# A change to a kernel

A Trainium2 kernel in raw Bass. Each change is traced through the code before it is run; then its result is given, and at the end why.

## The inputs

From the reference program:

~~~python
D_MODEL = 1024
BATCH = 1
SEQ = 512
DEPTH = 1
N_META = 16
EPS = 1e-6
POOL_WINDOWS = (2, 4, 8, 16)
N_POOL_GROUPS = 4
D_POOL = D_MODEL // 2
POOL_GROUP = D_POOL // N_POOL_GROUPS
N_HEADS = 8
D_LAT = D_MODEL // 8
N_IDX_HEADS = 8
D_IDX = 32
INDEX_SCALE = (N_IDX_HEADS ** -0.5) * (D_IDX ** -0.5)
ATTN_SCALE = D_LAT ** -0.5
Q_BLOCK = 128
TOP_K_MAX = 256
D_CONV = D_MODEL // 2
CONV_WIDTH = 3
N_BRANCH = 3
D_FF = -(-8 * D_MODEL // (3 * 256)) * 256
SPLITS = (D_POOL, N_HEADS * D_LAT, D_LAT, N_IDX_HEADS * D_IDX, D_IDX,
          N_IDX_HEADS, D_CONV, D_CONV, D_CONV, N_BRANCH * D_MODEL)
N_IN = sum(SPLITS)
PLE_DIM = 256
HEAD_DIM = 64
FOX_HEADS = 8
SB_HEADS = 8
FOX_WIDTH = FOX_HEADS * HEAD_DIM
SB_WIDTH = SB_HEADS * HEAD_DIM
D_FF_2 = 2816
FORGET_BIAS_INIT = 2.0
IN_SIZES = (FOX_WIDTH, FOX_WIDTH, FOX_WIDTH, FOX_HEADS, SB_WIDTH, SB_WIDTH, SB_WIDTH, D_MODEL, D_MODEL)
IN_WIDTH = 3 * FOX_WIDTH + FOX_HEADS + 3 * SB_WIDTH + 2 * D_MODEL
def setup_inputs(seed=0):
    out = dict(first_inputs(seed))
    for name, value in second_inputs(seed + 1).items():
        if name != "x":
            out[name + "_2"] = value
    return out
def setup_inputs(seed=0):
    import zlib
    import numpy as np
    out = dict(_drawn_inputs(seed))
    spreads = {}
    factors = {'b_gate': 8.0,
     'kv_norm_g': 3.856,
     'ffn1_norm_2': 2.801,
     'forget_bias_2': 45.992,
     'q_norm_2': 8.0,
     'k_norm_2': 8.0,
     'ffn2_norm_2': 3.363,
     'ple_norm_2': 54.576}
    for name, (base, spread) in spreads.items():
        noise = np.random.default_rng([zlib.crc32(name.encode()), seed]).standard_normal(out[name].shape)
        drawn = base * np.exp(spread * noise) if base else spread * noise
        out[name] = __import__('jax').numpy.asarray(drawn.astype(out[name].dtype))
    for name, factor in factors.items():
        out[name] = (out[name] * factor).astype(out[name].dtype)
    return out
~~~

## The kernel

This version passes the check below. Parts that the changes do not touch are left out, as marked.

~~~python
from contextlib import ExitStack
import concourse.bass as bass
from concourse import mybir
F32 = mybir.dt.float32
F32R = mybir.dt.float32r
ACT = mybir.ActivationFunctionType
ALU = mybir.AluOpType
AX = mybir.AxisListType
P = 128
D = 1024
DK = D // P
T = 512
META = 16
TM = T + META
HALF = TM // 2
QB = T // P
# ... lines 17 to 19 left out
HEADS = 8
D_LAT = 128
ATTN_SCALE = D_LAT ** -0.5
D_IDX = 32
# ... lines 24 to 27 left out
HEAD_DIM = 64
DOWN_K = (8, 8, 6)
NEG = -1.0e30
SEL_LO = 32
UNITS = 4
# ... lines 33 to 35 left out
KW = D_IDX + HEADS
S_FQ, S_FK, S_FV, S_FL, S_SQ, S_SK, S_SV, S_GF, S_GS = 0, 512, 1024, 1536, 1544, 2056, 2568, 3080, 4104
C_LAT, C_QI, C_Q, C_U, C_CC, C_CU, C_CB, C_AC, C_B, C_O = 0, 1, 2, 6, 8, 10, 12, 14, 26, 34
# ... lines 39 to 41 left out
C_PG, C_PP, N_CHUNKS = 169, 173, 174
V_N1, V_N2, V_FIN, V_F1, V_MX, V_F2, V_PL, V_BG, V_PS, V_CW, V_KV, V_QN, V_KN, V_ROWS, V_FP = (
    0, 8, 16, 24, 32, 40, 48, 56, 80, 84, 96, 97, 98, 99, 99)
SB_STEPS, _n = [], 0
for _third in range(48):
# ... lines 47 to 52 stand in the diff
    return t[:, n, :] if isinstance(n, int) else t[:, bass.ds(n, 1), :].rearrange("p o t -> p (o t)")
def col(t, n):
    return t[:, n:n + 1] if isinstance(n, int) else t[:, bass.ds(n, 1)]
def build(nc, I, out):
    with ExitStack() as ctx:
        def sb(name, shape, dt=F32):
            return ctx.enter_context(nc.sbuf_tensor(name, shape, dt))
        def sem(name):
            return ctx.enter_context(nc.semaphore(name))
        hT = sb("hT", [P, DK, TM])
        xh = sb("xh", [P, DK, TM], F32R)
        xl = sb("xl", [P, DK, TM], F32R)
# ... lines 65 to 68 left out
        rt = sb("rt", [P, TM])
        sq = sb("sq", [P, TM])
        ssum = sb("ssum", [P, TM])
        vec = sb("vec", [P, V_ROWS + DK])
        ident = sb("ident", [P, P])
        identr = sb("identr", [P, P], F32R)
        ones = sb("ones", [P, P])
# ... lines 76 to 80 left out
        eps = sb("eps", [P, 1])
        wi = sb("wi", [P, QB, HEADS])
# ... lines 83 to 91 left out
        def at(name, off, shape, dt=F32):
            n = 1
            for s in shape[1:]:
                n *= s
            assert off + n <= arena_cols, name
            return nc.alloc_sbuf_tensor_at(name, shape, dt, offset=start + 4 * off)
# ... lines 98 to 104 left out
        cT = at("cT", 0, [P, TM])
        ctok = at("ctok", 528, [P, QB + 1, P])
        qT = at("qT", 1168, [P, HEADS, T])
        ath = at("ath", 1168, [P, HEADS, T], F32R)
        sc = at("sc", 5264, [P, QB, TM])
        ah = at("ah", 7376, [P, 4, T], F32R)
        al = at("al", 9424, [P, 4, T], F32R)
        coh = at("coh", 11472, [P, 4, T], F32R)
# ... lines 113 to 119 stand in the diff
        u = at("u", 19760, [P, 4, TM])
        pooled = at("pooled", 15568, [P, 4, T])
        win = at("win", 17616, [P, 2, TM])
        cc = at("cc", 18672, [P, 4, TM])
        cv = at("cv", 20784, [P, TM])
# ... lines 125 to 165 left out
        ps = ctx.enter_context(nc.psum_tensor("ps", [P, 8, 512], F32))
        raw_in = [sem("raw_in0"), sem("raw_in1")]
        raw_taken = sem("raw_taken")
        w_hi = sem("w_hi")
        w_lo = sem("w_lo")
        tile_done = sem("tile_done")
        acc_free = sem("acc_free")
        consts, ones_done = sem("consts"), sem("ones_done")
        x_in, vec_in, misc_in = sem("x_in"), sem("vec_in"), sem("misc_in")
        x_turned, x_copied, vec_turned, vec_done = sem("x_turned"), sem("x_copied"), sem("vec_turned"), sem("vec_done")
        sq_done, ssum_done, xh_done, x_split = sem("sq_done"), sem("ssum_done"), sem("xh_done"), sem("x_split")
# ... lines 177 to 183 stand in the diff
        pooled_done, mix_done, ah_done, a_split = sem("pooled_done"), sem("mix_done"), sem("ah_done"), sem("a_split")
        co_done, coh_done, co_split = sem("co_done"), sem("coh_done"), sem("co_split")
        sig_done, mul_done, m_done, mh_done, m_split = (
            sem("sig_done"), sem("mul_done"), sem("m_done"), sem("mh_done"), sem("m_split"))
        silu_done, h_done, h_hi, h_split = sem("silu_done"), sem("h_done"), sem("h_hi"), sem("h_split")
        xn_done, gain_done = sem("xn_done"), sem("gain_done")
        sq2_done, ssum2_done, ms2_done, rt2_done = sem("sq2_done"), sem("ssum2_done"), sem("ms2_done"), sem("rt2_done")
        att = {k: {n: sem(f"{k}_{n}") for n in (
            "lg_ready", "mx_done", "lg_read", "exp_done", "p_ready", "pt_ready", "pt_copy_a", "pt_copy_d", "pv_ready", "hi_done",
            "y_split")} for k in ("dsa", "fox", "sb")}
        hq_done, hq_ss, hq_rt, hq_out = sem("hq_done"), sem("hq_ss"), sem("hq_rt"), sem("hq_out")
        rtok_turned, rtok_done = sem("rtok_turned"), sem("rtok_done")
        fz_done, ft_done, f_done, f_hi, f_lo, sel_done = (
            sem("fz_done"), sem("ft_done"), sem("f_done"), sem("f_hi"), sem("f_lo"), sem("sel_done"))
        z_capped, sp_done = sem("z_capped"), sem("sp_done")
        p_in, p_turned, p_copied, ph_done, p_split = (
            sem("p_in"), sem("p_turned"), sem("p_copied"), sem("ph_done"), sem("p_split"))
        o_done, o_turned, o_copied, o_out = sem("o_done"), sem("o_turned"), sem("o_copied"), sem("o_out")
        def bank(c, t):
            return 4 * (c % 2) + 2 * t
        def n_cols(c):
            if c == C_LAT:
                return DK * (P + KW)
            if c == C_FL:
                return DK * HEADS
            for d in C_D:
                if d <= c < d + 12 and (c - d) % 3 == 2:
                    return DOWN_K[2] * CW
# ... lines 212 to 217 stand in the diff
        block = ctx.enter_context(nc.Block())
        @block.sync
        def _(sp):
            def slot(c, k, w):
                return raw[:, c % 2, 0:k * w].rearrange("p (k n) -> p k n", k=k)
            def load(c, parts, per=0, i=None):
# ... lines 224 to 226 left out
                for dst, src in parts:
                    sp.dma_start(dst, src).then_inc(raw_in[c % 2], 16)
            def square(c, w, at_col, per=0, i=None):
                s = slot(c, DK, CW)
                sel = slice(at_col, at_col + CW) if isinstance(at_col, int) else bass.ds(sp.snap(at_col), CW)
# ... lines 232 to 236 left out
            def ffn(f, gate, up, down):
                with sp.Fori(0, FK // 2) as i:
# ... lines 239 to 243 left out
                with sp.Fori(0, 2) as i:
                    for j in range(2):
                        sel = bass.ds(sp.snap(i * (2 * CW) + j * CW), CW)
                        for r, kn in enumerate(DOWN_K):
                            c = C_D[f] + 3 * j + r
                            s = slot(c, kn, CW)
                            k0, hk = sum(DOWN_K[:r]), kn // 2
# ... lines 251 to 314 left out
        def _(pool):
            pool.memset(ident[:], 0.0).then_inc(consts, 1)
# ... lines 317 to 321 left out
            pool.affine_select(out=ident[:], in_=ident[:], compare_op=ALU.not_equal, fill=1.0, base=0, **tri).then_inc(consts, 1)
# ... lines 323 to 327 left out
            def low(c, per=0, i=None):
                n = n_cols(c)
                pool.wait_ge(w_hi, lin(c + 1, per, i))
                pool.tensor_tensor(wlo[:, c % 2, 0:n], raw[:, c % 2, 0:n], whi[:, c % 2, 0:n].bitcast(F32),
                                   ALU.subtract).then_inc(w_lo, 1)
            def run(c0, c1, body):
                with pool.Fori(0, (c1 - c0) // body) as i:
                    for j in range(body):
                        low(c0 + j, body, i)
# ... lines 337 to 358 left out
        def _(pe):
# ... lines 360 to 366 left out
            def chunk(c, hi, lo, per=0, i=None, X=None, full=(False, False), widths=(P, P), between=None, steps=None, ready=None):
                s, w = c % 2, sum(widths)
                pe.wait_ge(w_lo, lin(c + 1, per, i))
                for t in range(2):
                    if c >= 2:
                        pe.wait_ge(acc_free, lin(2 * (c - 2) + t + 1, 2 * per, i))
                    b, m, o0 = bank(c, t), widths[t], sum(widths[:t])
                    for k in range(DK):
                        if X is not None:
                            x_ready(X, k, t)
                        if ready is not None and t == 0:
                            pe.wait_ge(m_split, ready + k + 1)
                        w_of = lambda wt: wt[:, s, w * k + o0:w * k + o0 + m]
                        if full[t]:
                            for z in range(2):
                                cs = slice(HALF * z, HALF * z + HALF)
                                mm = passes(ps[0:m, b + z, 0:HALF], s, w_of, hi[:, k, cs], lo[:, k, cs], k == 0, k == DK - 1)
                        else:
                            cs = slice(0, T) if hi.shape[2] == T else slice(META, TM)
# ... lines 386 to 393 stand in the diff
            def norm_sums(S, c):
                pe.wait_ge(ssum_done, 9 * (S + 1))
                if S == 0:
                    for z in range(2):
                        mm = pe.matmul(ps[:, 5 + 2 * z, 0:HALF], ones[:], ssum[:, HALF * z:HALF * z + HALF], start=True, stop=True)
                else:
                    mm = pe.matmul(ps[:, bank(c + 1, 0) + 1, :], ones[:], ssum[:, META:TM], start=True, stop=True)
                if S == 2:
                    pe.wait_ge(ssum2_done, 9)
                    mm = pe.matmul(ps[:, bank(c + 1, 1) + 1, :], ones[:], ssum2, start=True, stop=True)
                mm.then_inc(ss_done, 1)
            def pair(c, hi_a, lo_a, hi_b, lo_b, per, i):
                s = c % 2
                pe.wait_ge(w_lo, lin(c + 1, per, i))
                for t in range(2):
                    pe.wait_ge(acc_free, lin(2 * (c - 2) + t + 1, 2 * per, i))
                    for z, (h, l) in enumerate(((hi_a, lo_a), (hi_b, lo_b))):
                        for k in range(4):
                            o = CW * (4 * z + k) + P * t
                            mm = passes(ps[:, bank(c, t) + z, :], s, lambda wt: wt[:, s, o:o + P],
                                        h[:, k, :], l[:, k, :], k == 0, k == 3)
                    mm.then_inc(tile_done, 1)
            def ffn(f, S, X):
# ... lines 417 to 423 left out
                with pe.Fori(0, 2) as i:
                    for j in range(2):
                        for r, kn in enumerate(DOWN_K):
                            cr, k0 = c + 3 * j + r, sum(DOWN_K[:r])
                            pe.wait_ge(w_lo, lin(cr + 1, 6, i))
                            if j == 0:
                                pe.wait_ge(h_split, FK * f + k0 + kn)
                            for t in range(2):
                                if r == 0:
                                    pe.wait_ge(acc_free, lin(2 * (c - 2 + j) + t + 1, 4 * j + 2 * t + 6, i))
                                for k in range(kn):
                                    o = CW * k + P * t
                                    mm = passes(ps[:, bank(c + j, t), :], cr % 2, lambda wt: wt[:, cr % 2, o:o + P],
                                                fh[:, k0 + k, :], fl[:, k0 + k, :], r == 0 and k == 0, r == 2 and k == kn - 1)
                                mm.then_inc(tile_done, 1)
            pe.wait_ge(consts, 9)
            pe.wait_ge(vec_in, 16 * 15)
            pe.transpose(ps[:, 7, 0:V_ROWS], vt[:], ident[0:V_ROWS, 0:V_ROWS]).then_inc(vec_turned, 1)
            pe.wait_ge(x_in, 32)
            for n in range(DK):
# ... lines 444 to 446 left out
                for q in range(QB):
                    pe.transpose(ps[:, b, P * q:P * q + P], xt[:, q, P * n:P * n + P], ident[:])
                if n == 3:
                    pe.wait_ge(vec_done, 1)
                pe.transpose(ps[:, b + 1, 0:META], mt[:, P * n:P * n + P], ident[0:META, 0:META]).then_inc(x_turned, 1)
# ... lines 452 to 491 stand in the diff
            pe.wait_ge(acc_free, 2 * C_CB)
            for g in range(4):
                pe.wait_ge(pooled_done, g + 1)
                pe.matmul(ps[:, 2 * g + 1, :], pwt[:, g, :], pooled[:, g, :], start=True, stop=True).then_inc(mix_done, 1)
            chunk(C_CB + 1, xh, xl)
            with pe.Fori(0, 2) as i:
                for q in range(2):
                    c = C_AC + 3 * q
                    chunk(c, xh, xl, 6, i)
                    chunk(c + 1, xh, xl, 6, i)
# ... lines 502 to 505 left out
            def attention(A, read, scores, key_tiles, value_piece, bank_left, extra=0):
# ... lines 507 to 510 left out
                def step(n):
                    if n + 2 < QB * HEADS:
                        qk(n + 2)
                    h, q = divmod(n, QB)
                    if n < QB * HEADS:
                        pe.wait_ge(A["p_ready"], n + 1)
                        if n >= 1:
                            pe.wait_ge(A["pt_copy_a"], n)
                            if extra:
                                pe.wait_ge(A["pt_copy_d"], n)
                        key_tiles(n, q).then_inc(A["pt_ready"], 1)
                    if h >= 1:
                        if q == 0:
                            pe.wait_ge(A["pt_copy_a"], n)
                            if extra:
                                pe.wait_ge(A["pt_copy_d"], n)
                            bank_left(h - 1)
                        mm = value_piece(h - 1, q)
                        if q == QB - 1:
                            mm.then_inc(A["pv_ready"], 1)
                return qk, step
            A = att["dsa"]
            pe.wait_ge(acc_free, 2 * C_B)
            def dsa_scores(n):
# ... lines 535 to 537 left out
                mm = pe.matmul(ps[:, b, 0:min(w, 512)], qT[:, h, P * q:P * q + P], cT[:, 0:min(w, 512)], start=True, stop=True)
                if w > 512:
                    mm = pe.matmul(ps[:, b + 1, 0:w - 512], qT[:, h, P * q:P * q + P], cT[:, 512:w], start=True, stop=True)
                return mm
            def dsa_turn(n, q):
                src = pr[:, n % 2]
# ... lines 544 to 546 left out
            def dsa_piece(h, q):
# ... lines 548 to 550 left out
                for j in ((0,), (1,), (2, 3))[q - 1]:
                    mm = pe.matmul(o[:, P * j:T], ctok[:, j, :], p[:, j, P * j:T], start=False, stop=j == QB - 1)
# ... lines 553 to 556 left out
            qk, step = attention(A, "mx_done", dsa_scores, dsa_turn, dsa_piece, dsa_split, extra=1)
# ... lines 558 to 577 left out
            pe.wait_ge(rs_done, 4)
            for q in range(QB):
                mm = pe.transpose(ps[:, 1, P * q:P * q + P], rs[:, META + P * q:META + P * q + P], ident[:])
            mm.then_inc(rtok_turned, 1)
            head_sums(0)
            head_sums(1)
            for n, c in ((2, C_FK), (4, C_FK + 1)):
                chunk(c, xh, xl)
                head_sums(n)
                head_sums(n + 1)
            def tokens(c, steps=None):
                s = c % 2
                pe.wait_ge(w_lo, c + 1)
                for t in range(2):
                    pe.wait_ge(acc_free, 2 * (c - 2) + t + 1)
                    for z in range(2):
                        q = 2 * t + z
                        o = ps[:, bank(c, t), CW * z:CW * z + CW]
                        for k in range(DK):
                            th, tl = (x[:, k, META + P * q:META + P * q + P] for x in (xh, xl))
                            ch, clo = (wt[:, s, CW * k:CW * k + CW] for wt in (whi, wlo))
                            pe.matmul(o, th, ch, start=k == 0, stop=False)
                            pe.matmul(o, th, clo, start=False, stop=False)
                            mm = pe.matmul(o, tl, ch, start=False, stop=k == DK - 1)
# ... lines 602 to 608 stand in the diff
                mm = passes(ps[0:HEADS, bank(C_FL, 0), :], 0, lambda wt: wt[:, C_FL % 2, HEADS * k:HEADS * k + HEADS],
                            xh[:, k, META:TM], xl[:, k, META:TM], k == 0, k == DK - 1)
            mm.then_inc(tile_done, 2)
            head_sums(6)
            head_sums(7)
            tokens(C_FV)
            tokens(C_FV + 1)
            F = att["fox"]
            def row(h):
                return HEAD_DIM * (h % 2)
            def fox_scores(n):
                h, q = divmod(n, QB)
# ... lines 621 to 626 left out
            def turn(n, q):
                for j in range(q + 1):
                    mm = pe.transpose(ps[:, 5, P * j:P * j + P], pu[:, n % UNITS, P * j:P * j + P], ident[:])
                return mm
# ... lines 631 to 641 left out
            qk, step = attention(F, "exp_done", fox_scores, turn, value_piece(vF), pair_split(F))
            pe.wait_ge(hq_out, 8)
            pe.wait_ge(f_lo, 1)
            pe.wait_ge(sel_done, 1)
            pe.wait_ge(rtok_done, 1)
            qk(0)
# ... lines 648 to 654 stand in the diff
                    tokens(c, steps=run)
            B = att["sb"]
            def sb_scores(n):
                h, q = divmod(n, QB)
# ... lines 659 to 663 left out
            qk, step = attention(B, "lg_read", sb_scores, turn, value_piece(vS), pair_split(B))
            pe.wait_ge(acc_free, 2 * C_SV)
            pe.wait_ge(F["exp_done"], QB * HEADS)
            qk(0)
            qk(1)
# ... lines 669 to 677 stand in the diff
                for q in range(2):
                    pair(C_MX + q, yfh, yfl, ysh, ysl, 2, i)
            with pe.Fori(0, 2) as i:
                for j in range(2):
                    chunk(C_O2 + j, m2h, m2l, 2, i, ready=DK)
            ffn(2, 4, 4)
            chunk(C_PG, xh, xl, X=5, between=lambda: norm_sums(5, C_PG))
            chunk(C_PG + 1, xh, xl)
            pe.wait_ge(p_in, 16)
            pe.wait_ge(rs_done, 6)
            for j in range(2):
                for q in range(QB):
                    mm = pe.transpose(ps[:, 1 + 2 * j, P * q:P * q + P], pt[:, q, P * j:P * j + P], ident[:])
                mm.then_inc(p_turned, 1)
            chunk(C_PG + 2, xh, xl)
            chunk(C_PG + 3, xh, xl)
# ... lines 694 to 696 left out
            def turn_back(n):
# ... lines 698 to 700 left out
                for q in range(QB):
                    mm = pe.transpose(ps[:, 2 * (n % 4), P * q:P * q + P], hT[:, n, META + P * q:META + P * q + P], ident[:])
                mm.then_inc(o_turned, 1)
            for n in range(DK):
                if n >= 4:
                    pe.wait_ge(acc_free, 2 * C_PP + n - 3)
                for k in range(2):
                    o = D * k + P * n
                    mm = passes(ps[:, 2 * (n % 4) + 1, :], 0, lambda wt: wt[:, C_PP % 2, o:o + P],
                                pTh[:, k, :], pTl[:, k, :], k == 0, k == 1)
                mm.then_inc(tile_done, 1)
# ... lines 712 to 716 left out
        def _(act):
# ... lines 718 to 727 left out
            def high(c, per=0, i=None):
                n = n_cols(c)
                act.wait_ge(raw_in[c % 2], raw_level(c, per, i))
                if c >= 2:
                    act.wait_ge(tile_done, lin(2 * (c - 1), 2 * per, i))
                act.activation(whi[:, c % 2, 0:n], raw[:, c % 2, 0:n], ACT.Copy).then_inc(w_hi, 1)
            def gained(n, gain, per=0, i=None, lo=META):
                nn = lin(n, per, i)
                act.activation(one(xh, nn)[:, lo:TM], one(hT, nn)[:, lo:TM], ACT.Copy,
                               scale=col(vec, lin(gain + n, per, i))).then_inc(xh_done, 1)
# ... lines 738 to 740 left out
            def square(n, per=0, i=None, lo=META):
                act.activation(sq[:, lo:TM], one(hT, lin(n, per, i))[:, lo:TM], ACT.Square).then_inc(sq_done, 1)
            def feed(S, n, gain, per=0, i=None):
# ... lines 744 to 748 left out
                if S == 2:
                    act.activation(sq2, one(hT, lin(n, per, i))[:, META:TM], ACT.Square,
                                   scale=col(vec, lin(V_FIN + n, per, i))).then_inc(sq2_done, 1)
            def root(S):
                act.wait_ge(ss_done, S + 1)
                if S == 0:
                    act.activation(rt[:, 0:HALF], ps[:, 5, 0:HALF], ACT.Sqrt, bias=eps[:], scale=1.0 / D)
                    act.activation(rt[:, HALF:TM], ps[:, 7, 0:HALF], ACT.Sqrt, bias=eps[:], scale=1.0 / D).then_inc(rt_done, 1)
                else:
                    c = {1: C_F[0], 2: C_F[1], 3: C_FQ, 4: C_F[2], 5: C_PG}[S]
                    act.activation(rt[:, META:TM], ps[:, bank(c + 1, 0) + 1, :], ACT.Sqrt,
                                   bias=eps[:], scale=1.0 / D).then_inc(rt_done, 1)
            def ffn(f, S, gain):
                c = C_F[f]
                def up(c, n, per=0, i=None):
# ... lines 764 to 767 left out
                    act.activation(one(fh, lin(n, per, i)), tmp[:, 3, :], ACT.Copy).then_inc(h_hi, 1)
                root(S)
                if f == 1:
                    act.wait_ge(ms2_done, 1)
                    act.activation(rt[:, META:TM], ssum2, ACT.Sqrt, bias=eps[:], scale=1.0 / D).then_inc(rt2_done, 1)
# ... lines 773 to 785 left out
            def project(c, S, gain):
                with act.Fori(0, 2) as i:
                    for j in range(2):
# ... lines 789 to 792 left out
                        high(c + j + 2, 2, i)
            act.wait_ge(vec_turned, 1)
            act.activation(vec[:, 0:V_ROWS], ps[:, 7, 0:V_ROWS], ACT.Copy).then_inc(vec_done, 1)
            act.wait_ge(vec_done, 1)
            for n in range(DK):
                act.wait_ge(x_turned, n + 1)
                act.activation(hT[:, n, META:TM], ps[:, 2 * (n % 4), :], ACT.Copy).then_inc(x_copied, 1)
                act.activation(hT[:, n, 0:META], ps[:, 2 * (n % 4) + 1, 0:META], ACT.Copy).then_inc(x_copied, 1)
                act.wait_ge(x_copied, 2 * n + 2)
                gained(n, V_N1, lo=0)
                if n == 0:
                    high(0)
            high(1)
            for n in range(DK):
                added(0, n)
                square(n, lo=0)
            act.wait_ge(ones_done, 1)
# ... lines 810 to 839 stand in the diff
                act.wait_ge(co_done, g + 1)
                act.activation(coh[:, g, :], co[:], ACT.Copy).then_inc(coh_done, 1)
            for g in range(4):
                act.wait_ge(mix_done, g + 1)
                act.activation(ah[:, g, :], ps[:, 2 * g + 1, :], ACT.Copy, scale=col(vec, V_PS + g)).then_inc(ah_done, 1)
            high(C_CB + 3)
            for g in range(2, 4):
                act.wait_ge(co_done, g + 1)
                act.activation(coh[:, g, :], co[:], ACT.Copy).then_inc(coh_done, 1)
            def gate(c, kind, q, bias, per, i):
                for t in range(2):
                    act.wait_ge(acc_free, lin(2 * c + t + 1, 2 * per, i))
                    g = tmp[:, 2 * kind + t, :]
                    b = {} if bias is None else {"bias": col(vec, lin(bias + 2 * q + t, 4, i))}
                    act.activation(g, g, ACT.Sigmoid, **b).then_inc(sig_done, 1)
            with act.Fori(0, 2) as i:
                for q in range(2):
                    c = C_AC + 3 * q
                    high(c + 2, 6, i)
# ... lines 859 to 866 left out
            def copy_turned(A, n, bank_no, turned):
# ... lines 868 to 871 left out
                act.activation(turned[h % 2][:, 0:q + 1, P * q:P * q + P],
                               ps[:, bank_no, 0:P * (q + 1)].rearrange("p (j t) -> p j t", j=q + 1),
                               ACT.Copy).then_inc(A["pt_copy_a"], 1)
            A = att["dsa"]
# ... lines 876 to 883 left out
            for n in range(QB * HEADS + QB):
# ... lines 885 to 888 left out
                if n % QB == QB - 1 and n >= QB:
                    h = n // QB - 1
                    act.wait_ge(A["pv_ready"], h + 1)
                    act.activation(ath[:, h, :], ps[:, 6 + h % 2, :], ACT.Copy).then_inc(A["hi_done"], 1)
            def merged(hi, n, t, buf, m0, per, i):
                act.wait_ge(m_done, lin(m0 + n, per, i))
                act.activation(one(hi, lin(n - 1, per, i)), buf, ACT.Copy).then_inc(mh_done, 1)
            with act.Fori(0, 4) as i:
                for t in range(2):
                    act.wait_ge(acc_free, lin(2 * C_B + t + 1, 4, i))
                    act.activation(tmpb[:, t, :], tmpb[:, t, :], ACT.Sigmoid,
                                   bias=col(vec, lin(V_BG + DK + t, 2, i))).then_inc(sig_done, 1)
# ... lines 901 to 909 left out
            def head_root(n):
                act.wait_ge(hq_ss, n + 1)
                act.activation(rtq[:, n % 4, :], ps[:, 5 + 2 * (n % 2), :], ACT.Sqrt, bias=eps[:],
                               scale=1.0 / HEAD_DIM).then_inc(hq_rt, 1)
            def head_square(n, c):
# ... lines 915 to 917 left out
                act.activation(rtq[:, n % 4, :], qs[:, n % 4, :], ACT.Square).then_inc(hq_done, 1)
# ... lines 919 to 941 left out
            F = att["fox"]
# ... lines 943 to 965 left out
            B = att["sb"]
# ... lines 967 to 1023 left out
        def _(dve):
            steps = [0]
            def link(ins):
                ins.then_inc(dve_seq, 1)
                steps[0] += 1
                dve.wait_ge(dve_seq, steps[0])
            def stt(o, a, s, b, op0, op1):
                return dve.scalar_tensor_tensor(o, a, s, b, op0, op1)
# ... lines 1032 to 1056 left out
            def closing_root():
# ... lines 1058 to 1061 left out
                dve.tensor_tensor(ssum2, ssum2, ps[:, bank(C_F[1] + 1, 1) + 1, :], ALU.mult).then_inc(ms2_done, 1)
                for n in range(DK):
                    x = hT[:, n, META:TM]
                    stt(x, x, vec[:, V_FIN + n:V_FIN + n + 1], r, ALU.mult, ALU.mult).then_inc(xn_done, 1)
# ... lines 1066 to 1068 left out
                dve.tensor_tensor(rsx, rsx, r, ALU.mult).then_inc(rs_done, 1)
                dve.wait_ge(rs_done, 3)
            rsx = rs[:, META:TM]
            rs2 = rs[:].rearrange("p (z t) -> p z t", z=2)
            def done(c, t, per=0, i=None):
                dve.wait_ge(tile_done, lin(2 * c + t + 1, 2 * per, i))
            def scaled(o, c, t, per=0, i=None):
                done(c, t, per, i)
                dve.tensor_tensor(o, ps[0:o.shape[0], bank(c, t), :], rsx[0:o.shape[0]], ALU.mult).then_inc(acc_free, 1)
            def scaled_full(o, c, t):
                done(c, t)
                m, b = o.shape[0], bank(c, t)
                dve.tensor_tensor(o.rearrange("p (z t) -> p z t", z=2), ps[0:m, b:b + 2, 0:HALF], rs2[0:m],
                                  ALU.mult).then_inc(acc_free, 1)
            def update(n, b, factor, inc, per=0, i=None):
                x = one(hT, lin(n, per, i))[:, META:TM]
                stt(x, ps[:, b, :], factor, x, ALU.mult, ALU.add).then_inc(acc_free, inc)
            def ffn(f, S, factor, gain):
# ... lines 1087 to 1091 left out
                with dve.Fori(0, FK // 2) as i:
                    for j in range(2):
# ... lines 1094 to 1098 left out
                        dve.tensor_tensor(tmp[:, 3, :], tmp[:, 1, :], tmp[:, 2, :], ALU.mult).then_inc(h_done, 1)
                        dve.wait_ge(h_hi, lin(n + 1, 2, i))
                        nn = lin(j, 2, i)
                        dve.tensor_tensor(one(fl, nn), tmp[:, 3, :], one(fh, nn).bitcast(F32), ALU.subtract).then_inc(h_split, 1)
# ... lines 1103 to 1115 left out
            def project(c, S, gain):
                clear(S)
                with dve.Fori(0, 2) as i:
                    for j in range(2):
                        for t in range(2):
                            n = 2 * j + t
                            done(c + j, t, 2, i)
                            update(n, bank(c + j, t), 1.0, 1, 4, i)
                            dve.wait_ge(acc_free, lin(2 * (c + j) + t + 1, 4, i))
                            feed(S, n, gain, 4, i)
            dve.memset(eps[:], EPS)
            dve.memset(ones[:], 1.0).then_inc(ones_done, 1)
            clear(0)
            dve.wait_ge(consts, 9)
            dve.tensor_copy(identr[:], ident[:])
            dve.tensor_scalar(causalr[:], causal[:], -1.0, None, ALU.mult)
            dve.tensor_copy(strictr[:], strict[:])
            dve.wait_ge(vec_done, 1)
            dve.tensor_tensor(vec[:, V_FP:V_FP + DK], vec[:, V_FIN:V_FIN + DK], vec[:, V_F1:V_F1 + DK], ALU.mult).then_inc(gain_done, 1)
            dve.wait_ge(gain_done, 1)
            for n in range(DK):
                split(0, n, V_N1, lo=0)
            for n in range(DK):
                add_square(0, n, lo=0)
# ... lines 1140 to 1171 stand in the diff
                    for _ in range(TOP_K // 8):
                        link(dve.max(m8[:], s))
                        link(dve.match_replace(s, m8[:], s, TAKEN))
                        yield
                    link(dve.tensor_scalar(s, s, TAKEN, NEG, ALU.not_equal, ALU.mult))
                    link(dve.tensor_tensor(diag, diag, causal[:], ALU.add))
                    yield
            steps_of_search = search()
# ... lines 1180 to 1188 stand in the diff
                    dve.wait_ge(pooled_done, g)
                for d in range(g + 1):
                    sh, lo = 1 << d, (2 << d) - 1
                    nxt = win[:, d % 2, :]
                    link(dve.tensor_tensor(nxt[:, lo:TM], cur[:, lo:TM], cur[:, lo - sh:TM - sh], ALU.add))
                    cur = nxt
                stt(pooled[:, g, :], cur[:, META:TM], 1.0 / (2 << g), u[:, g, META:TM], ALU.mult, ALU.subtract).then_inc(pooled_done, 1)
            for j in range(2):
                for t in range(2):
                    scaled_full(u[:, 2 * j + t, :], C_U + j, t)
                some_search(5)
                dve.wait_ge(acc_free, 2 * (C_U + j) + 2)
# ... lines 1201 to 1203 left out
            for j in range(2):
                for t in range(2):
                    scaled_full(cc[:, 2 * j + t, :], C_CC + j, t)
                some_search(7)
            for j in range(2):
                for t in range(2):
# ... lines 1210 to 1214 left out
                    for r in (1, 2):
                        w = V_CW + 4 * r + g
                        link(stt(cy[:, g, :], cv[:, META - 2 + r:TM - 2 + r], vec[:, w:w + 1], cy[:, g, :], ALU.mult, ALU.add))
                some_search(5)
            def gated_conv(c):
                for t in range(2):
                    g = 2 * (c - C_CB) + t
# ... lines 1222 to 1225 left out
                    dve.tensor_tensor(co[:], co[:], cy[:, g, :], ALU.mult).then_inc(co_done, 1)
                    dve.wait_ge(coh_done, g + 1)
                    dve.wait_ge(co_done, g + 1)
                    dve.tensor_tensor(col_[:, g, :], co[:], coh[:, g, :].bitcast(F32), ALU.subtract).then_inc(co_split, 1)
            gated_conv(C_CB)
            for g in range(4):
                dve.wait_ge(ah_done, g + 1)
                stt(al[:, g, :], ps[:, 2 * g + 1, :], vec[:, V_PS + g:V_PS + g + 1], ah[:, g, :].bitcast(F32),
                    ALU.mult, ALU.subtract).then_inc(a_split, 1)
# ... lines 1235 to 1247 stand in the diff
                        dve.wait_ge(sig_done, lin(4 * q + 2 + t + 1, 8, i))
                        dve.tensor_tensor(tmp[:, t, :], tmp[:, t, :], ps[:, b, :], ALU.mult).then_inc(mul_done, 1)
                        dve.tensor_tensor(tmp[:, 2 + t, :], tmp[:, 2 + t, :], ps[:, b + 1, :], ALU.mult).then_inc(acc_free, 1)
                        dve.wait_ge(mul_done, lin(2 * q + t + 1, 4, i))
# ... lines 1252 to 1257 stand in the diff
                dve.tensor_scalar(probs, probs, rden[:, n:n + 1], None, ALU.mult).then_inc(A["p_ready"], 1)
            A = att["dsa"]
            def dsa_unit(n):
                w, b = META + P * (n % QB + 1), 2 * (n % 2)
# ... lines 1262 to 1265 left out
                dve.tensor_tensor_reduce(lm[:, n % 2, 0:w], logits, sc[:, n % QB, 0:w], -1.0, 3.0e38, ALU.add, ALU.min,
                                         nmx[:, n:n + 1]).then_inc(A["mx_done"], 1)
            def dsa_meta(n):
                h, q = divmod(n, QB)
# ... lines 1270 to 1276 left out
            for n in range(QB * HEADS + QB):
# ... lines 1278 to 1283 left out
                if n % QB == QB - 1 and n >= QB:
                    h = n // QB - 1
                    dve.wait_ge(A["hi_done"], h + 1)
                    dve.tensor_tensor(atl[:, h, :], ps[:, 6 + h % 2, :], ath[:, h, :].bitcast(F32),
                                      ALU.subtract).then_inc(A["y_split"], 1)
            def merged(lo_part, hi_part, buf, n, m0, per, i):
                nn = lin(n, per, i)
                dve.wait_ge(mh_done, lin(m0 + n + 1, per, i))
                dve.tensor_tensor(one(lo_part, nn), buf, one(hi_part, nn).bitcast(F32), ALU.subtract).then_inc(m_split, 1)
            with dve.Fori(0, 4) as i:
                for t in range(2):
                    scaled(tmpb[:, t, :], C_B, t, 2, i)
                for t in range(2):
# ... lines 1297 to 1299 left out
                    dve.tensor_tensor(g, g, ps[:, bank(C_B + 1, t), :], ALU.mult).then_inc(acc_free, 1)
                    dve.wait_ge(acc_free, lin(2 * (C_B + 1) + t + 1, 4, i))
                    dve.tensor_tensor(g, g, one(msum, lin(t, 2, i)), ALU.add).then_inc(m_done, 1)
# ... lines 1303 to 1312 left out
            def head_normed(n):
# ... lines 1314 to 1319 left out
                stt(dst[:, n % 4, :], qs[:, n % 4, :], vec[:, g:g + 1], r, ALU.mult, ALU.mult).then_inc(hq_out, 1)
# ... lines 1321 to 1357 left out
            F = att["fox"]
# ... lines 1359 to 1389 left out
            B = att["sb"]
# ... lines 1391 to 1465 left out
~~~

## The check

Each version is built for the chip and then run in the instruction-level simulator with its race detector on. The run must end, and the outputs must be finite and agree with the reference within bounds. A version can fail by a data race, a semaphore race, a deadlock, NaN or inf, wrong values, a read of memory that it has not written, or a refusal by the build. The simulator fills memory that was never written with NaN and refuses most reads of bytes that still belong to an earlier tile.

## Change 1, to the kernel above

~~~diff
--- before.py
+++ after.py
@@ -47,6 +47,9 @@
     _k = 1 if _third < 18 or _third % 3 != 1 and _third < 42 or _third in (44, 47) else 0
     SB_STEPS.append(range(_n, _n + _k))
     _n += _k
+SCORES = [(q, h, k0, min(k0 + w, META + P * (q + 1)))
+          for q in range(QB) for w in [META + P * (q + 1) if q < QB - 1 else HALF]
+          for h in range(HEADS) for k0 in range(0, META + P * (q + 1), w)]
 def lin(value, per=0, i=None):
     return value if i is None else i * per + value
 def one(t, n):
@@ -113,7 +116,10 @@
         col_ = at("col_", 13520, [P, 4, T], F32R)
         cl = at("cl", 15568, [P, TM])
         kw = at("kw", 16096, [KW, TM])
-        kiT = at("kiT", 16624, [P, TM])
+        qst = at("qst", 7376, [3 * D_IDX, HEADS, T], F32R)
+        kst = at("kst", 11472, [3 * D_IDX, TM], F32R)
+        qih = at("qih", 12000, [P, 2, T], F32R)
+        qil = at("qil", 13024, [P, 2, T], F32R)
         qiT = at("qiT", 17152, [P, 2, T])
         rl = at("rl", 18176, [P, 2, TM])
         rc = at("rc", 19232, [P, TM])
@@ -177,7 +183,8 @@
         ss_done, rt_done, rs_done = sem("ss_done"), sem("rt_done"), sem("rs_done")
         dve_seq = sem("dve_seq")
         act_seq = sem("act_seq")
-        ki_rep, wi_turned, wi_done = sem("ki_rep"), sem("wi_turned"), sem("wi_done")
+        ks_hi, ks_lo, qi_hi, qi_lo, qst_in, wi_turned, wi_done = (
+            sem("ks_hi"), sem("ks_lo"), sem("qi_hi"), sem("qi_lo"), sem("qst_in"), sem("wi_turned"), sem("wi_done"))
         s_ready, relu_done, score_acc = sem("s_ready"), sem("relu_done"), sem("score_acc")
         csq_done, css_done, crt_done, c_done, c_turned, ctok_done = (
             sem("csq_done"), sem("css_done"), sem("crt_done"), sem("c_done"), sem("c_turned"), sem("ctok_done"))
@@ -212,6 +219,8 @@
             return CH
         def raw_level(c, per, i):
             return lin(32 * (c // 2 + 1), 16 * per, i)
+        def score_bank(n):
+            return 2 * (n % 4) + 1
         kin = "(k p) n -> p k n"
         w1 = I["w_in"][0].rearrange(kin, p=P)
         w2 = I["w_in_2"][0].rearrange(kin, p=P)
@@ -386,8 +395,8 @@
                             mm = passes(ps[0:m, b, :], s, w_of, hi[:, k, cs], lo[:, k, cs], k == 0, k == DK - 1)
                         if k == DK - 1:
                             mm.then_inc(tile_done, 1)
-                        if steps and k in THIRDS:
-                            steps(3 * t + THIRDS.index(k))
+                        if steps:
+                            steps(t, k)
                     if t == 0 and between:
                         between()
             THIRDS = (2, 5, DK - 1)
@@ -452,40 +461,42 @@
             pe.wait_ge(x_copied, 12)
             chunk(C_LAT, xh, xl, X=0, full=(True, True), widths=(P, KW))
             chunk(C_QI, xh, xl, between=lambda: norm_sums(0, C_QI))
-            chunk(C_Q, xh, xl)
-            pe.wait_ge(acc_free, 2)
-            for q in range(QB):
-                mm = pe.transpose(ps[:, 1, HEADS * q:HEADS * q + HEADS], kw[D_IDX:KW, META + P * q:META + P * q + P],
-                                  ident[D_IDX:KW, D_IDX:KW])
-            mm.then_inc(wi_turned, 1)
-            pe.wait_ge(ki_rep, 64)
-            pe.wait_ge(acc_free, 2 * C_QI + 2)
+            def latent_sums():
+                pe.wait_ge(csq_done, 1)
+                for z in range(2):
+                    mm = pe.matmul(ps[:, 5 + 2 * z, 0:HALF], ones[:], sq[:, HALF * z:HALF * z + HALF], start=True, stop=True)
+                mm.then_inc(css_done, 1)
+                for q in range(QB):
+                    mm = pe.transpose(ps[:, 1, HEADS * q:HEADS * q + HEADS], kw[D_IDX:KW, META + P * q:META + P * q + P],
+                                      ident[D_IDX:KW, D_IDX:KW])
+                mm.then_inc(wi_turned, 1)
+            chunk(C_Q, xh, xl, between=latent_sums)
+            def score(n):
+                q, h, k0, k1 = SCORES[n]
+                if n >= 4:
+                    pe.wait_ge(relu_done, n - 3)
+                pe.matmul(ps[:, score_bank(n), 0:k1 - k0], qst[:, h, P * q:P * q + P], kst[:, k0:k1],
+                          start=True, stop=True).then_inc(s_ready, 1)
+            pe.wait_ge(qst_in, 16 * 12)
+            pe.wait_ge(ks_hi, 2)
+            pe.wait_ge(ks_lo, 1)
             pe.wait_ge(wi_done, 1)
-            for n in range(QB * HEADS):
-                q, h = divmod(n, HEADS)
-                wq = (META + P * (q + 1)) // 2
-                g = D_IDX * (h % 4)
-                if n >= 2:
-                    pe.wait_ge(relu_done, n - 1)
-                for z in range(2):
-                    mm = pe.matmul(ps[:, 4 + 2 * (n % 2) + z, 0:wq], qiT[g:g + D_IDX, h // 4, P * q:P * q + P],
-                                   kiT[g:g + D_IDX, wq * z:wq * z + wq], start=True, stop=True)
-                mm.then_inc(s_ready, 1)
-            pe.wait_ge(csq_done, 1)
-            pe.wait_ge(acc_free, 2 * C_Q + 1)
-            for z in range(2):
-                mm = pe.matmul(ps[:, z, 0:HALF], ones[:], sq[:, HALF * z:HALF * z + HALF], start=True, stop=True)
-            mm.then_inc(css_done, 1)
-            pe.wait_ge(relu_done, QB * HEADS)
-            chunk(C_Q + 1, xh, xl)
-            pe.wait_ge(c_done, 1)
-            for q in range(QB):
-                pe.transpose(ps[:, 5, P * q:P * q + P], cT[:, META + P * q:META + P * q + P], ident[:])
-            pe.transpose(ps[0:META, 7, 0:P], cT[:, 0:META], ident[:]).then_inc(c_turned, 1)
-            chunk(C_Q + 2, xh, xl)
-            chunk(C_Q + 3, xh, xl)
+            pe.wait_ge(crt_done, 1)
+            for j in range(3):
+                def run(t, k):
+                    n = DK * (2 * j + t) + k
+                    if n < len(SCORES):
+                        score(n)
+                chunk(C_Q + 1 + j, xh, xl, steps=run)
+            def turn_latents():
+                pe.wait_ge(relu_done, len(SCORES))
+                pe.wait_ge(c_done, 1)
+                for q in range(QB):
+                    pe.transpose(ps[:, 5, P * q:P * q + P], cT[:, META + P * q:META + P * q + P], ident[:])
+                pe.transpose(ps[0:META, 7, 0:P], cT[:, 0:META], ident[:]).then_inc(c_turned, 1)
+            chunk(C_U, xh, xl, full=(True, True), between=turn_latents)
             pe.wait_ge(ctok_done, 2)
-            for c in range(C_U, C_CB):
+            for c in range(C_U + 1, C_CB):
                 chunk(c, xh, xl, full=(True, True))
             chunk(C_CB, xh, xl)
             pe.wait_ge(misc_in, 32)
@@ -602,7 +613,7 @@
                             if z and k == DK - 1:
                                 mm.then_inc(tile_done, 1)
                             if steps and (z, k) in ((0, 4), (1, 2), (1, DK - 1)):
-                                steps(3 * t + ((0, 4), (1, 2), (1, DK - 1)).index((z, k)))
+                                steps(t, THIRDS[((0, 4), (1, 2), (1, DK - 1)).index((z, k))])
             pe.wait_ge(w_lo, C_FL + 1)
             pe.wait_ge(acc_free, 2 * (C_FL - 2) + 1)
             for k in range(DK):
@@ -648,7 +659,9 @@
             qk(1)
             for j in range(6):
                 c = C_SQ + j
-                run = lambda third: step(6 * j + third)
+                def run(t, k):
+                    if k in THIRDS:
+                        step(6 * j + 3 * t + THIRDS.index(k))
                 if c < C_SV:
                     chunk(c, xh, xl, steps=run)
                 else:
@@ -669,9 +682,10 @@
             pe.wait_ge(acc_free, 2 * C_GF)
             pe.wait_ge(F["y_split"], 4)
             for j in range(8):
-                def run(third):
-                    for n in SB_STEPS[6 * j + third]:
-                        step(n)
+                def run(t, k):
+                    if k in THIRDS:
+                        for n in SB_STEPS[6 * j + 3 * t + THIRDS.index(k)]:
+                            step(n)
                 chunk(C_GF + j, xh, xl, steps=run)
             pe.wait_ge(B["y_split"], 4)
             with pe.Fori(0, 2) as i:
@@ -810,30 +824,37 @@
             root(0)
             high(C_LAT + 2)
             act.wait_ge(acc_free, 2 * C_LAT + 2)
+            act.activation(sq[:], cl[:], ACT.Square).then_inc(csq_done, 1)
+            for z in range(2):
+                act.activation(kst[D_IDX * z:D_IDX * z + D_IDX, :], kw[0:D_IDX, :], ACT.Copy).then_inc(ks_hi, 1)
+            high(C_QI + 2)
+            act.wait_ge(acc_free, 2 * C_QI + 2)
+            act.activation(qih[:], qiT[:], ACT.Copy).then_inc(qi_hi, 1)
+            act.wait_ge(qi_hi, 1)
+            act.wait_ge(qi_lo, 1)
             for g in range(4):
-                act.dma_start(kiT[D_IDX * g:D_IDX * g + D_IDX, :], kw[0:D_IDX, :]).then_inc(ki_rep, 16)
-            act.activation(sq[:], cl[:], ACT.Square).then_inc(csq_done, 1)
-            high(C_QI + 2)
+                for part, src in enumerate((qih, qil, qih)):
+                    act.dma_start(qst[D_IDX * part:D_IDX * part + D_IDX, g:HEADS:4, :],
+                                  src[D_IDX * g:D_IDX * g + D_IDX, :, :]).then_inc(qst_in, 16)
+            act.wait_ge(css_done, 1)
+            act.wait_ge(rs_done, 1)
+            act.activation(rt[:, 0:HALF], ps[:, 5, 0:HALF], ACT.Sqrt, bias=eps[:], scale=1.0 / D_LAT)
+            act.activation(rt[:, HALF:TM], ps[:, 7, 0:HALF], ACT.Sqrt, bias=eps[:], scale=1.0 / D_LAT).then_inc(crt_done, 1)
             high(C_Q + 2)
-            for n in range(QB * HEADS):
-                q = n // HEADS
-                wq = (META + P * (q + 1)) // 2
+            for n, (q, h, k0, k1) in enumerate(SCORES):
                 act.wait_ge(s_ready, n + 1)
                 if n >= 2:
                     act.wait_ge(score_acc, n - 1)
-                b = 4 + 2 * (n % 2)
-                act.activation(rl[:, n % 2, 0:2 * wq].rearrange("p (z k) -> p z k", z=2), ps[:, b:b + 2, 0:wq],
-                               ACT.Relu).then_inc(relu_done, 1)
-            act.wait_ge(css_done, 1)
-            act.activation(rt[:].rearrange("p (z t) -> p z t", z=2), ps[:, 0:2, 0:HALF], ACT.Sqrt,
-                           bias=eps[:], scale=1.0 / D_LAT).then_inc(crt_done, 1)
-            high(C_Q + 3)
+                act.activation(rl[:, n % 2, 0:k1 - k0], ps[:, score_bank(n), 0:k1 - k0], ACT.Relu).then_inc(relu_done, 1)
+                if n % (2 * DK) == 2 * DK - 1:
+                    high(C_Q + 3 + n // (2 * DK))
+            high(C_Q + 5)
             act.wait_ge(c_turned, 1)
             act.activation(ctok[:, 0:QB, :].rearrange("p q d -> p (q d)"), ps[:, 5, :], ACT.Copy).then_inc(ctok_done, 1)
             act.activation(ctok[0:META, QB, :], ps[0:META, 7, 0:P], ACT.Copy).then_inc(ctok_done, 1)
             act.dma_start(pwt[:], I["pool_w"][0].rearrange("g c d -> c g d")).then_inc(misc_in, 16)
             act.dma_start(fbias[:], I["forget_bias_2"][0].rearrange("(h o) -> h o", o=1)).then_inc(misc_in, 16)
-            for c in range(C_Q + 2, C_CB):
+            for c in range(C_U, C_CB):
                 high(c + 2)
             high(C_CB + 2)
             for g in range(2):
@@ -1140,32 +1161,35 @@
             root(0)
             scaled_full(cl[:], C_LAT, 0)
             scaled_full(kw[:], C_LAT, 1)
+            dve.wait_ge(acc_free, 2 * C_LAT + 2)
+            dve.wait_ge(ks_hi, 1)
+            dve.tensor_tensor(kst[2 * D_IDX:3 * D_IDX, :], kw[0:D_IDX, :], kst[0:D_IDX, :].bitcast(F32), ALU.subtract).then_inc(ks_lo, 1)
             for t in range(2):
                 scaled(qiT[:, t, :], C_QI, t)
-            def query(c):
-                for t in range(2):
-                    done(c, t)
-                    stt(qT[:, 2 * (c - C_Q) + t, :], ps[:, bank(c, t), :], ATTN_SCALE, rsx, ALU.mult, ALU.mult).then_inc(acc_free, 1)
-            query(C_Q)
+            dve.wait_ge(acc_free, 2 * C_QI + 2)
+            dve.wait_ge(qi_hi, 1)
+            dve.tensor_tensor(qil[:], qiT[:], qih[:].bitcast(F32), ALU.subtract).then_inc(qi_lo, 1)
+            def query(c, t):
+                done(c, t)
+                stt(qT[:, 2 * (c - C_Q) + t, :], ps[:, bank(c, t), :], ATTN_SCALE, rsx, ALU.mult, ALU.mult).then_inc(acc_free, 1)
+            query(C_Q, 0)
             dve.wait_ge(wi_turned, 1)
             dve.tensor_scalar(wi[:].rearrange("p q h -> p (q h)"), ps[:, 1, 0:QB * HEADS], INDEX_SCALE, None,
                               ALU.mult).then_inc(wi_done, 1)
             dve.wait_ge(wi_done, 1)
-            for n in range(QB * HEADS):
-                q, h = divmod(n, HEADS)
-                w = META + P * (q + 1)
+            query(C_Q, 1)
+            def add_score(n):
+                q, h, k0, k1 = SCORES[n]
+                r, a = rl[:, n % 2, 0:k1 - k0], sc[:, q, k0:k1]
                 dve.wait_ge(relu_done, n + 1)
                 if h == 0:
-                    dve.tensor_scalar(sc[:, q, 0:w], rl[:, n % 2, 0:w], wi[:, q, h:h + 1], None, ALU.mult).then_inc(score_acc, 1)
+                    dve.tensor_scalar(a, r, wi[:, q, h:h + 1], None, ALU.mult).then_inc(score_acc, 1)
                 else:
                     dve.wait_ge(score_acc, n)
-                    stt(sc[:, q, 0:w], rl[:, n % 2, 0:w], wi[:, q, h:h + 1], sc[:, q, 0:w], ALU.mult, ALU.add).then_inc(score_acc, 1)
-            dve.wait_ge(crt_done, 1)
-            link(dve.reciprocal(rc[:], rt[:]))
-            stt(cT[:], cl[:], vec[:, V_KV:V_KV + 1], rc[:], ALU.mult, ALU.mult).then_inc(c_done, 1)
-            dve.wait_ge(score_acc, QB * HEADS)
+                    stt(a, r, wi[:, q, h:h + 1], a, ALU.mult, ALU.add).then_inc(score_acc, 1)
             def search():
                 for q in range(QB):
+                    dve.wait_ge(score_acc, max(n for n in range(len(SCORES)) if SCORES[n][0] == q) + 1)
                     w = META + P * (q + 1)
                     s, diag = sc[:, q, 0:w], sc[:, q, w - P:w]
                     link(stt(diag, causal[:], -TAKEN / -NEG, diag, ALU.mult, ALU.add))
@@ -1180,9 +1204,16 @@
             def some_search(n):
                 for _ in range(n):
                     next(steps_of_search, None)
-            for c in range(C_Q + 1, C_U):
-                query(c)
-                some_search(10)
+            for j in range(3):
+                for t in range(2):
+                    for n in range(DK * (2 * j + t), min(DK * (2 * j + t + 1), len(SCORES))):
+                        add_score(n)
+                    query(C_Q + 1 + j, t)
+                    if j == 2 and t == 0:
+                        dve.wait_ge(crt_done, 1)
+                        link(dve.reciprocal(rc[:], rt[:]))
+                        stt(cT[:], cl[:], vec[:, V_KV:V_KV + 1], rc[:], ALU.mult, ALU.mult).then_inc(c_done, 1)
+                    some_search(2)
             def pool_group(g):
                 cur = u[:, g, :]
                 if g:
@@ -1235,13 +1266,13 @@
             some_search(5)
             gated_conv(C_CB + 1)
             dve.wait_ge(co_split, 4)
-            some_search(1000)
-            with dve.Fori(0, 2) as i:
+            for i in range(2):
                 for q in range(2):
                     c = C_AC + 3 * q
                     for kind in range(2):
                         for t in range(2):
                             scaled(tmp[:, 2 * kind + t, :], c + kind, t, 6, i)
+                        some_search(2)
                     for t in range(2):
                         done(c + 2, t, 6, i)
                         b = bank(c + 2, t)
@@ -1252,6 +1283,8 @@
                         dve.wait_ge(acc_free, lin(2 * (c + 2) + t + 1, 12, i))
                         dve.tensor_tensor(one(msum, lin(2 * q + t, 4, i)), tmp[:, t, :], tmp[:, 2 + t, :], ALU.add).then_inc(m_done, 1)
                     dve.wait_ge(m_done, lin(2 * q + 2, 4, i))
+                    some_search(2)
+            some_search(1000)
             def normalise(A, n, probs):
                 dve.wait_ge(A["exp_done"], n + 1)
                 link(dve.reciprocal(rden[:, n:n + 1], den[:, n:n + 1]))
~~~

### Trace

1. The diff, hunk by hunk.
   - `SCORES` is a new table of (q, h, k0, k1).
   - Arena: `kiT` goes. `qst` (7376), `kst` (11472), `qih` (12000) and `qil` (13024) come, over `ah`/`al`/`coh`/`col_`.
   - Semaphores: `ki_rep` goes; `ks_hi`, `ks_lo`, `qi_hi`, `qi_lo`, `qst_in` come. `score_bank(n)` gives PSUM banks 1, 3, 5, 7.
   - `chunk`, `tokens` and both `run` users: `steps` now takes (t, k).
   - PE: latent sums inside `C_Q`, scores inside chunks 3 to 5, latent transposes inside `C_U`.
   - ACT: split copies, 12 DMAs, an earlier latent root, relus with `high` mixed in.
   - DVE: `ks_lo`, `qi_lo`, `add_score`, and the search spread out.
   - DVE AC loop: `Fori` becomes a Python loop with search steps inside.

2. SCORES. For q=0,1,2 the w is 144, 272, 400, with one piece per head, so n=0..23. For q=3, w=HALF=264 and k0 is 0 or 264, so n=24..39. That is 40 entries. PE uses `n = DK * (2 * j + t) + k`: j=0 gives 0..15, j=1 gives 16..31, and j=2,t=0 gives 32..39; the t=1 slots are empty by `if n < len(SCORES)`. DVE uses the same groups. The widest piece is 400 fp32, inside one bank. Counts agree.

3. Arena. `qst` is 8*512=4096 columns, 7376..11472, exactly `ah`+`al`. `kst` ends at 12000, `qih` at 13024, `qil` at 14048, inside `coh`/`col_`. Could `coh` or `ah` be written while PE still reads `qst`/`kst`? ACT writes them after `act.wait_ge(s_ready, n + 1)` for n=39, and DVE writes `al`/`col_` after `relu_done` 40. The DMA reads of `qih`/`qil` end before PE passes `qst_in` 192, which precedes every score. Closed for the printed buffers; other `at` lines are left out.

4. New operands. `kst` rows are k_hi, k_hi, k_lo; `qst` rows are q_hi, q_lo, q_hi. The product is hi·hi + lo·hi + hi·lo. Rows 0..63 come from the two ACT copies (`ks_hi` 2) and rows 64..95 from DVE (`ks_lo` 1). DVE's two SBUF inputs both start at partition 0, so the Trainium skill's rule on inputs in different quadrants of one VectorE instruction does not bite. DMA `qst[..., g:HEADS:4, :]` takes heads g and g+4 from `src[32g:32g+32, :, :]`, matching the old `h % 4`, `h // 4`. Twelve DMAs of 16 make 192 = `16 * 12`, the full count. Every byte of `qst` has a writer before the first score.

5. Latent sums. `ps` banks 5 and 7 hold the norm sums until ACT's `root(0)` reads them. PE waits `csq_done`, which ACT increments after that root and after `acc_free` 2, so banks 1, 5, 7 and `kw` are settled. ACT overwrites `rt` after `rs_done` 1, hence after DVE used the old root. PE waits `crt_done` and `wi_done` before scores touch banks 5, 7 and 1. Closed.

6. Order of `high`: 2, 3, 4, then n=15 gives `C_Q + 3` = 5, n=31 gives 6, after the loop 7, then 8..13, then 14. No gap. Could `high(5)` deadlock? It needs `tile_done` 8, so chunk 3 complete. Score 15 is issued after chunk 3's last increment, because `steps(t, k)` follows `then_inc(tile_done, 1)`. `high(6)` needs 10, chunk 4 complete, which score 31 likewise follows. Chunk 4 needs `w_lo` 5, from `high(4)` before the loop; chunk 5 needs 6, from n=15. No cycle.

7. DVE side. `query(2,0)`, `query(2,1)` give `acc_free` 5 and 6; group (0,0) adds 0..7 and then gives 7. Chunk 5 t=0 needs 7, while its scores come later. Score n waits `relu_done` n-3, relu n waits `score_acc` n-1, add n waits relu n+1: a forward chain. Within q=3, piece n waits `score_acc` n, covering piece n-2 in the same columns. Closed.

8. Search waits are 8, 16, 24, 40. Two steps follow each group of 8. Only q=3 could start too early, and that would need at most two steps per q; the value of `TOP_K` is left out, but the search also has one step beyond its `TOP_K // 8`. This closes for `TOP_K` of 16 or more.

9. Bank reuse by scores. Score n waits for `relu_done` n-3, so relu n-4 has left the same bank. Chunks 3 to 5 are not full and use banks 4, 6, 0, 2, 4, 6 only. Who guards the last four scores, n=36..39 in banks 1, 3, 5, 7? `turn_latents` has `pe.wait_ge(relu_done, len(SCORES))`, but it is `between`, run only after t=0 of `chunk(C_U, ..., full=(True, True), ...)`.

10. Chunk 6, t=0: `bank(6, 0)` = 0 and full writes `ps[0:m, b + z, 0:HALF]` for z=0,1, so banks 0 and 1. Bank 1 is `score_bank(36)`. PE's waits after issuing score 36 are: `relu_done` 34, 35, 36 for scores 37, 38, 39 (36 covers relus 0..35 only); chunk 5 t=1 `acc_free` 8; chunk 6 `w_lo` 7; `acc_free` 2*(6-2)+0+1 = 9.

11. Does any of these imply relu 36? `w_lo` 7 follows `high(6)`, issued right after relu 31. `acc_free` 9 is `query(4, 0)`, in DVE group j=1,t=0, which has added only 16..23. Neither reaches relu 36. X is None and `ready` is None, so no other wait is printed; the body of `passes` is left out, but it receives no score count. So ACT's read of `ps[:, 1, 0:264]` (relu 36: q=3, h=6, k0=0) and PE's first write to bank 1 at k=0 of chunk 6 are unordered.

12. Could time hide it? Chunk 5 t=1 lies between, so ACT will often be ahead, but ACT waits `score_acc` 35 and DVE does search steps in between. Nothing orders the pair on any schedule. The Trainium skill's PSUM page states that TensorE writing a bank quadrant while ScalarE reads it is a collision, and the hardware does not stall.

13. Bank 3 (n=37) is written at t=1, after `turn_latents`; banks 5 and 7 are written inside it after the wait. Only bank 1 is exposed.

14. AC loop. With integer i, `lin` gives integers, `one(msum, ...)` takes the plain branch, and banks repeat since 6 chunks keep parity. `link` counts `dve_seq` in Python, which the unrolling keeps valid. `some_search(1000)` still precedes the attention. Closed.

15. Weighing: no build refusal, unwritten read or deadlock was found. One gap exists on every schedule: PE's chunk 6 t=0 write of bank 1 against ACT's relu of score 36. The race detector should report it.

Verdict before the run: it fails with a data race (chance of passing: 6 in 100).

### Result

The version was refused by the build.

~~~text
ValueError: only gpsimd can initiate dmas that cast (dtypes that differ, or float32r to float32r), but attempted to cast in_=AP(tensor=SBTensorHandle(name='qih_68', shape=VecI64([128, 2, 512]), dtype=dt.float32r, base_partition=0, manual_sbuf_range=(177984, 182080), manual_base_name='qih', donated_from=None), offset=0, ap=[[1024, 32], [512, 2], [1, 512]], const_val=None, runtime_checks=(), dep_tracking_offset=None) to out=AP(tensor=SBTensorHandle(name='qst_66', shape=VecI64([96, 8, 512]), dtype=dt.float32r, base_partition=0, manual_sbuf_range=(159488, 175872), manual_base_name='qst', donated_from=None), offset=0, ap=[[4096, 32], [2048, 2], [1, 512]], const_val=None, runtime_checks=(), dep_tracking_offset=None)
  line 1496, in kernel: build(nc, args, o)
  line 730, in build: @block.scalar
  line 837, in _: act.dma_start(qst[D_IDX * part:D_IDX * part + D_IDX, g:HEADS:4, :],
~~~

## Trying a fix

The message stops at the first pass of the ACT loop in `build`: `act.dma_start` copies `qih`, float32r, with pattern [[1024, 32], [512, 2], [1, 512]], into `qst`, float32r, with [[4096, 32], [2048, 2], [1, 512]]. The shapes agree; the types are the fault. The change declares `qih`, `qil` and `qst` as F32R, and a float32r to float32r transfer counts as a cast, which only gpsimd may start. All twelve copies share the line. The values are rounded already, so a repair needs only a byte copy: both sides viewed as F32. This keeps the ACT queue and the `qst_in` count. Steps 9 to 12 also found a real gap: nothing makes chunk `C_U`, t=0, wait for relu 36 before writing bank 1, so the wait on `relu_done` has to precede that chunk.

~~~diff
--- before.py
+++ after.py
@@ -490,9 +490,9 @@
                 chunk(C_Q + 1 + j, xh, xl, steps=run)
             def turn_latents():
-                pe.wait_ge(relu_done, len(SCORES))
                 pe.wait_ge(c_done, 1)
                 for q in range(QB):
                     pe.transpose(ps[:, 5, P * q:P * q + P], cT[:, META + P * q:META + P * q + P], ident[:])
                 pe.transpose(ps[0:META, 7, 0:P], cT[:, 0:META], ident[:]).then_inc(c_turned, 1)
+            pe.wait_ge(relu_done, len(SCORES))
             chunk(C_U, xh, xl, full=(True, True), between=turn_latents)
             pe.wait_ge(ctok_done, 2)
@@ -835,6 +835,6 @@
             for g in range(4):
                 for part, src in enumerate((qih, qil, qih)):
-                    act.dma_start(qst[D_IDX * part:D_IDX * part + D_IDX, g:HEADS:4, :],
-                                  src[D_IDX * g:D_IDX * g + D_IDX, :, :]).then_inc(qst_in, 16)
+                    act.dma_start(qst[D_IDX * part:D_IDX * part + D_IDX, g:HEADS:4, :].bitcast(F32),
+                                  src[D_IDX * g:D_IDX * g + D_IDX, :, :].bitcast(F32)).then_inc(qst_in, 16)
             act.wait_ge(css_done, 1)
             act.wait_ge(rs_done, 1)
~~~

With F32 on both sides the DMA is a plain copy of 4-byte words, and the count stays 192. The moved wait cannot deadlock: relus 36 to 39 need only scores already issued and adds that DVE reaches after `query(4, 1)`, whose chunk is complete. The main risk is a build rule that wants the writer of a float32r matmul operand to write float32r. Left-out arena tenants are a smaller risk. Chance of passing: 72 in 100.

The patched version passed the check.

The pass confirms that the build takes the F32 views and that the outputs agree with the reference; the patched version was not run on a chip. The patch cures the fault. The moved wait was never run alone, so the run does not prove it; it asks for 40 where bank 1 needs 37, giving up the overlap of relus 37 to 39 with t=0 of chunk `C_U`. The 40 could stay in `turn_latents`, with 37 before the chunk.

## Why change 1 failed

The Trainium skill's DMA page gives the deciding rule: a float32r source is read as float32, so a float32r destination always casts, and only SWDGE casts. ACT's queue is HWDGE. Before the change the DMAs copied `kw` to `kiT`, both F32, so no cast arose. For bank 1 the rule is that a TensorE write and a ScalarE read of one bank and quadrant need an order; the old kernel waited for every relu before `chunk(C_Q + 1, xh, xl)`.

On a chip. The build refuses this version, so no program exists and nothing reaches a chip.

The trace in hindsight. Step 4 stopped short. It checked the DMA's head stride, source slices and count of 192, then closed on "Every byte of `qst` has a writer before the first score". It never checked whether an ACT-issued DMA may write an `F32R` tensor. The printed declarations of `qst`, `qih` and `qil`, `act.dma_start` and the DMA page's float32r sentence would have shown the refusal. Step 15's "no build refusal" rested on that omission, and the verdict, right that the version fails, named the wrong failure: the race detector never ran.

The race of steps 9 to 12 is a separate finding that no run tested alone, since the build stopped first and the patched version mends both. By the printed waits, relu 36's read of bank 1 and chunk 6's write there are unordered in the failing version. The patched version orders them with `pe.wait_ge(relu_done, len(SCORES))` before `chunk(C_U, ...)`. Even a correct race finding had to rank below a build refusal, which comes earlier.

To carry over. When a change adds a DMA or changes the dtype of an operand of one, check dtypes and issuing queue together. Dtypes that differ, or float32r to float32r, make it a cast, which only gpsimd may issue. Where, as here, both tensors are in SBUF and the values are rounded already, viewing both sides as F32 makes it a plain copy, which ACT's queue may issue too.
